# A change to a kernel

A Trainium2 kernel in raw Bass. Each change is traced through the code before it is run; then its result is given, and at the end why.

## The inputs

From the reference program:

~~~python
D_MODEL = 2048
BATCH = 1
SEQ = 256
DEPTH = 1
CHUNK = 64
EPS = 1e-6
S5_GROUPS = 32
S5_GROUP_DIM = 16
S5_WIDTH = S5_GROUPS * S5_GROUP_DIM
S5_STATE = 64
S5_DT_MIN = 1e-3
S5_DT_MAX = 1e-1
HG_HEADS = 6
HG_DK = 128
HG_DV = 128
HG_KEY_WIDTH = HG_HEADS * HG_DK
HG_WIDTH = HG_HEADS * HG_DV
ML_HEADS = 4
ML_DH = 192
ML_WIDTH = ML_HEADS * ML_DH
ML_CONV = 4
MIX_WIDTH = S5_WIDTH + HG_WIDTH + ML_WIDTH
N_BRANCH = 3
FFN_DIM = 5632
FFN_CONV = 3
IN_WIDTHS = (S5_WIDTH,
             HG_KEY_WIDTH, HG_KEY_WIDTH,
             HG_WIDTH, HG_WIDTH,
             ML_WIDTH, ML_WIDTH, ML_WIDTH,
             ML_HEADS, ML_HEADS,
             N_BRANCH * D_MODEL)
IN_TOTAL = 12040
_first_inputs = first_inputs
_narrow_inputs = first_inputs
MLA_HEADS = 8
Q_LORA = 512
KV_LORA = 512
QK_NOPE = 128
QK_ROPE = 64
V_DIM = 128
ROPE_THETA = 10000.0
Q_BLOCK = 128
DIL_HEADS = 8
DIL_DIM = 128
DIL_PATTERNS = ((128, 1), (512, 4), (2048, 16))
DIL_BLOCK = 64
N_BRANCH_2 = 2
def setup_inputs(seed=0):
    out = dict(first_inputs(seed))
    for name, value in second_inputs(seed + 1).items():
        if name != "x":
            out[name + "_2"] = value
    return out
def setup_inputs(seed=0):
    import zlib
    import numpy as np
    out = dict(_drawn_inputs(seed))
    spreads = {}
    factors = {'g_mix_2': 8.0,
     'b_gate_2': 8.0,
     'g_cq_2': 8.0,
     'w_uq_2': 8.0,
     'g_ckv_2': 8.0,
     'w_ukv_2': 6.286,
     'g_q_nope_2': 8.0,
     'g_q_rope_2': 8.0,
     'g_k_nope_2': 8.0,
     'g_k_rope_2': 8.0,
     'g_q_dil_2': 64.0,
     'g_k_dil_2': 64.0,
     'w_o_mla_2': 6.285,
     'g_ffn_2': 29.765}
    for name, (base, spread) in spreads.items():
        noise = np.random.default_rng([zlib.crc32(name.encode()), seed]).standard_normal(out[name].shape)
        drawn = base * np.exp(spread * noise) if base else spread * noise
        out[name] = __import__('jax').numpy.asarray(drawn.astype(out[name].dtype))
    for name, factor in factors.items():
        out[name] = (out[name] * factor).astype(out[name].dtype)
    return out
~~~

## The kernel

This version passes the check below. Parts that the changes do not touch are left out, as marked.

~~~python
from contextlib import ExitStack
import numpy as np
import concourse.bass as bass
from concourse import mybir
F32 = mybir.dt.float32
R32 = mybir.dt.float32r
I32 = mybir.dt.int32
ALU = mybir.AluOpType
ACT = mybir.ActivationFunctionType
AX = mybir.AxisListType
P = 128
T = 256
TB = T // P
D = 2048
KT = D // P
EPS = 1e-6
RING = 4
UNIT = KT * P
AHEAD = 2
S5_TILES = 4
S5_STATES = 16
S5_STEPS = 8
S5_SIDE = 16
S5_ROWS = 32
# ... lines 25 to 33 left out
SPLIT_UP = 34
# ... lines 35 to 52 left out
U0, CX0, F0, O0, Q0, OG0 = 0, 4, 10, 16, 22, 28
M_TILES = 34
PIECES = []
for _h in range(ML):
    _j = 3 * (_h // 2)
    PIECES.append([(_j, 0, 128, 0), (_j + 1, 0, 64, 128)] if _h % 2 == 0
                  else [(_j + 1, 64, 128, 0), (_j + 2, 0, 128, 64)])
# ... lines 60 to 72 stand in the diff
WHOLE2 = 3
SPLIT2 = IN2 + GATES2 + TOKENS2
class Count:
    def __init__(self, sem):
        self.sem, self.base, self.i, self.per, self.k = sem, 0, None, 0, 0
    def add(self, n=1):
        self.k += n
    def value(self):
        if self.i is None or self.per == 0:
            return self.base + self.k
        return self.i * self.per + (self.base + self.k)
    def enter(self, i, per):
        self.base, self.k, self.i, self.per = self.base + self.k, 0, i, per
    def leave(self, rounds):
        assert self.k == self.per, (self.k, self.per)
        self.base, self.k, self.i, self.per = self.base + self.per * rounds, 0, None, 0
class Units:
    def __init__(self, landed, rounded, lowered, consumed, drained):
        self.pos = 0
        self.landed, self.rounded, self.lowered, self.consumed, self.drained = (
            [Count(s) for s in sems] for sems in (landed, rounded, lowered, consumed, drained))
    def next(self, drained=True, split=False):
        s = self.pos % RING
        self.pos += 1
        self.landed[s].add(16)
        before, free = self.consumed[s].value(), self.drained[s].value()
        self.consumed[s].add()
        if split:
            self.rounded[s].add()
            self.lowered[s].add()
        if drained:
            self.drained[s].add()
        return s, self.landed[s].value(), before, self.consumed[s].value(), free
    def enter(self, i, turns=1, drained=1, split=0):
        self.turns = turns
        for counts, per in ((self.landed, 16), (self.rounded, split), (self.lowered, split),
                            (self.consumed, 1), (self.drained, drained)):
            for c in counts:
                c.enter(i, per * turns)
    def leave(self, n):
        self.pos += (n - 1) * self.turns * RING
        for c in self.landed + self.rounded + self.lowered + self.consumed + self.drained:
            c.leave(n)
    def skip(self, n, drained=True, split=False):
        for _ in range(n):
            self.next(drained, split)
    def align(self, slot):
        while self.pos % RING != slot:
            self.pos += 1
    def token_flags(self, odd):
        return [(q < 2) == odd for q in range(RING)]
    def token_banks(self, odd):
        return [(self.pos + q) % RING for q, kept in enumerate(self.token_flags(odd)) if kept]
    def skip_tokens(self, groups, first=False):
        for g in range(groups):
            for kept in self.token_flags((g % 2 == 1) != first):
                self.next(kept, True)
    def all_drained(self):
        return [(c.sem, c.value()) for c in self.drained]
def build(nc, t, out):
    with ExitStack() as ctx:
        def sb(name, shape, dt=F32):
            return ctx.enter_context(nc.sbuf_tensor(name, shape, dt))
        def alias(name, base, shape, at=0, more=0):
            return nc.alloc_sbuf_tensor_at(name, shape, R32, offset=base + at * T * 4 + more)
# ... lines 138 to 140 left out
        hT = sb("hT", [P, KT, T])
# ... lines 142 to 149 left out
        s5c = sb("s5c", [P, 16, S5_STATES])
# ... lines 151 to 156 left out
        ARENA = nc.sbuf_bytes_remaining // 4 // 16 * 16
        arena = sb("arena", [P, ARENA])
        arena_base = nc.sbuf_base - ARENA * 4
        def tiles(at, n):
            assert at + n * T <= ARENA, (at + n * T, ARENA)
            return arena[:, at:at + n * T].rearrange("p (k t) -> p k t", t=T)
# ... lines 163 to 165 left out
        in2_early = alias("in2_early", hT_base, [P, 8, 2, T])
        in2_mid = alias("in2_mid", arena_base, [P, 3, 2, T], 88)
        in2_next = alias("in2_next", arena_base, [P, 1, 2, T], 127)
        in2_late = alias("in2_late", arena_base, [P, KT - LATE, 2, T], 0)
        in2 = [part[:, k] for part, n in ((in2_early, 8), (in2_mid, 3), (in2_next, 1), (in2_late, KT - LATE))
               for k in range(n)]
# ... lines 172 to 178 stand in the diff
        half_low = alias("half_low", ring_base, [P, RING, HALF])
        half_high = alias("half_high", ring_base, [P, RING, HALF], 2 * UNIT // T)
        y2_all, y2_band = alias("y2_all", arena_base, [P, HEADS, T], 0), alias("y2_band", arena_base, [P, HEADS, T], 26)
        y2_low = alias("y2_low", arena_base, [P, 26, T], 0)
        up_early, up_late = alias("up_early", hT_base, [P, 8, 2, T]), alias("up_late", arena_base, [P, 8, 2, T], 78)
        ups = [part[:, k] for part in (up_early, up_late) for k in range(8)]
        acts_both = alias("acts_both", arena_base, [P, 2, FF_TILES, T], 0)
        acts_low, acts_high = acts_both[:, 0], acts_both[:, 1]
        MT = tiles(0, M_TILES)
        VN = arena[:, 34 * T:46 * T].rearrange("p (b h c) -> p b h c", b=TB, c=P)
        W = 94 * T
        CONV, CA, QH, KH = tiles(78 * T, 6), MT[:, CX0:CX0 + 6], tiles(W + 6 * T, 6), tiles(W + 12 * T, 6)
        rows = arena[0:ML, W + 18 * T:W + 24 * T].rearrange("p (k t) -> p k t", t=T)
        MB, TH = tiles(W + 24 * T, 4), tiles(W + 28 * T, 4)
        PM = arena[:, W:W + 6 * T].rearrange("p (h c) -> p h c", h=ML)
        HH, MSQ = CA, QH
        HK, HPR, HX1 = tiles(W, 6), tiles(W + 6 * T, 6), tiles(W + 12 * T, 6)
        HX0, HF, HQ = MT[:, CX0:CX0 + 6], MT[:, F0:F0 + 6], MT[:, Q0:Q0 + 6]
        PD = tiles(W + 18 * T, 6)
# ... lines 198 to 209 stand in the diff
        sum2, square2 = arena[:, 129 * T:130 * T], arena[:, 130 * T:131 * T]
        final_rs, mix2_rs = arena[:, 42 * T:43 * T], arena[:, 43 * T:44 * T]
        in2_rs = arena[:, 44 * T:45 * T]
        P2 = tiles(8 * T, 26)
        VD = arena[:, 34 * T:42 * T].rearrange("p (b h c) -> p b h c", b=TB, c=P)
        G2 = tiles(46 * T, GATES2)
# ... lines 216 to 218 left out
        SQE, MSE, RSE = tiles(78 * T, 8), tiles(86 * T, 1), tiles(87 * T, 1)
        SQ, MS, RS = tiles(94 * T, 8), tiles(102 * T, 8), tiles(110 * T, 8)
        band = tiles(118 * T, 6)
        CQ, CKV, KR = P2[:, 0:4], P2[:, 4:8], P2[:, 8:10]
        QD, KD = P2[:, 10:18], P2[:, 18:26]
        OA = P2[:, 0:8]
        ES = [SQ[:, 0:2], SQ[:, 2:4]]
        PS = [SQ[:, 4:6], SQ[:, 6:8]]
        BS = [RS[:, 4:6], RS[:, 6:8]]
        bank = [ctx.enter_context(nc.psum_tensor(f"bank{i}", [P, 2, T], F32)) for i in range(8)]
        bank_row = [b[:].rearrange("p a t -> p (a t)") for b in bank]
        def sem(name):
            return ctx.enter_context(nc.semaphore(name))
        landed = [sem(f"unit_landed{s}") for s in range(RING)]
        rounded = [sem(f"unit_rounded{s}") for s in range(RING)]
        lowered = [sem(f"unit_lowered{s}") for s in range(RING)]
        consumed = [sem(f"unit_consumed{s}") for s in range(RING)]
        drained = [sem(f"bank_drained{s}") for s in range(RING)]
# ... lines 237 to 245 left out
        norm_mean, norm_rooted, norm_done = sem("norm_mean"), sem("norm_rooted"), sem("norm_done")
        norm_rows, norm_spread = sem("norm_rows_ready"), sem("norm_rows_spread")
        conv_ready, conv_act, qk_ready = sem("ml_conv_ready"), sem("ml_conv_act"), sem("ml_qk_ready")
        if_summed, rows_abs, rows_log, rows_ready, rows_thr = (sem("ml_if_summed"), sem("ml_rows_abs"),
# ... lines 250 to 255 left out
        ml_done = sem("ml_done")
        hg_x, hg_scored, hg_taken, hg_out, hg_kept = (sem("hg_x"), sem("hg_scored"), sem("hg_taken"),
                                                      sem("hg_out"), sem("hg_kept"))
# ... lines 259 to 266 stand in the diff
        h_rounded, h_lowered = sem("h_rounded"), sem("h_lowered")
        half_landed = [sem(f"half_landed{s}") for s in range(RING)]
        half_rounded = [sem(f"half_rounded{s}") for s in range(RING)]
        half_lowered = [sem(f"half_lowered{s}") for s in range(RING)]
        half_consumed = [sem(f"half_consumed{s}") for s in range(RING)]
# ... lines 272 to 289 left out
        def v(name, n=0, rows_=P):
            c = VAT[name] + n
            return vec[0:rows_, c:c + 1]
        def all_tiles(sq, n):
            return [[(ones[:], sq[:, k]) for k in range(n)]]
        def picked(h, part=0):
# ... lines 296 to 329 left out
        def _(sp):
            units = Units(landed, rounded, lowered, consumed, drained)
            gains = VAT["mix_norm"] + KT
            def load_x(g):
                sp.dma_start(xT[:, 4 * g:4 * g + 4], t["xT"][:, 4 * g:4 * g + 4]).then_inc(x_landed[g], 16)
            def load(src, cols=UNIT):
                s, _, before, _, _ = units.next(False)
                if not isinstance(before, int) or before > 0:
                    sp.wait_ge(consumed[s], before)
                sp.dma_start(ring[:, s, 0:cols], src).then_inc(landed[s], 16)
            def stream(src, rounds, cols=UNIT):
                with sp.Fori(0, rounds) as i:
                    units.enter(i, drained=0)
# ... lines 343 to 346 left out
            sp.dma_start(vec[:, 0:gains], t["vec"][:, 0:gains]).then_inc(gain_landed, 16)
# ... lines 348 to 352 left out
            sp.dma_start(vec[:, gains:], t["vec"][:, gains:]).then_inc(vec_landed, 16)
            for j in range(2, RING):
                load(w[j])
            sp.dma_start(cst[:], t["cst"]).then_inc(cst_landed, 16)
            sp.dma_start(pick[:], t["pick"]).then_inc(cst_landed, 16)
            sp.dma_start(w_if[:], t["w_if"]).then_inc(cst_landed, 16)
            sp.dma_start(hmask, t["hmask"]).then_inc(hmask_landed, 16)
# ... lines 360 to 362 left out
            halves = Units(half_landed, half_rounded, half_lowered, half_consumed, drained)
            def load_half(src, cols=HALF, after=None):
                s, _, before, _, _ = halves.next(False)
                if after is None:
                    sp.wait_ge(half_consumed[s], before)
                else:
                    for q in after:
                        sp.wait_ge(consumed[q], units.consumed[q].value())
                sp.dma_start(half_raw[:, s, 0:cols], src).then_inc(half_landed[s], 16)
            def load_gate(c):
                m, n = gate_of(c)
                for half in range(2):
                    load_half(t["w_gates"][KT * m + n][:, half * HALF:(half + 1) * HALF])
            for part in range(2):
                for half in range(2):
                    c = slice(half * 4 * ML_DH, (half + 1) * 4 * ML_DH)
                    load_half(t["w_qk"][part][:, c], 4 * ML_DH, after=[part, part + 2])
            for c in range(19):
# ... lines 381 to 391 stand in the diff
            free[2:] = [c.value() for c in halves.consumed[2:]]
            for half in range(2):
                load_half(t["w_glu"][0][:, half * HALF:(half + 1) * HALF])
            glu = [c.value() for c in halves.consumed[0:2]]
            def load_over(src, after):
                s, _, before, _, _ = units.next(False)
                sp.wait_ge(consumed[s], before)
                for q, n in after:
                    sp.wait_ge(half_consumed[q], n)
                sp.dma_start(ring[:, s], src).then_inc(landed[s], 16)
# ... lines 402 to 417 left out
            sp.dma_start(band, t["band"]).then_inc(band_landed, 16)
# ... lines 419 to 426 left out
            for a, b in stores:
                sp.wait_ge(down_drained[0], 1 + KT // 2 + (b + 1) // 2)
                if b > a + 1 or b % 2 == 0:
                    sp.wait_ge(down_drained[1], 1 + KT // 2 + b // 2)
                sp.dma_start(out[:, a:b], xT[:, a:b]).then_inc(x_stored, 16)
            sp.wait_ge(x_stored, 16 * len(stores))
        @block.tensor
        def _(pe):
            units = Units(landed, rounded, lowered, consumed, drained)
# ... lines 436 to 439 left out
            def mm(o, lhsT, rhs, first=True, last=True):
                return nc.tensor.matmul(o, lhsT, rhs, start=first, stop=last)
# ... lines 442 to 560 left out
            casts = [0]
# ... lines 562 to 627 left out
            halves = Units(half_landed, half_rounded, half_lowered, half_consumed, drained)
            halves.drained = units.drained
            def take_half():
                s, there, _, _, _ = halves.next(False)
                pe.wait_ge(half_landed[s], there)
                return s
            def gate():
                at = (halves.pos + 1) % RING
                free = halves.drained[at].value()
                if free > 0:
                    pe.wait_ge(drained[at], free)
                for half in range(2):
                    s, _, _, _, _ = halves.next(half == 1, True)
                    pe.wait_ge(half_lowered[s], halves.lowered[s].value())
                    for j in range(KT // 2):
                        k, c = KT // 2 * half + j, slice(j * P, (j + 1) * P)
                        mm(bank[at][:, 0], half_high[:, s, c], h_high[:, k], k == 0, False)
                        mm(bank[at][:, 0], half_high[:, s, c], h_low[:, k], False, False)
                        last = mm(bank[at][:, 0], half_low[:, s, c], h_high[:, k], False, k == KT - 1)
                    last.then_inc(half_consumed[s], 1)
            pe.wait_ge(conv_act, 1)
            for part in range(2):
                if part:
                    pe.wait_ge(qk_ready, 1)
                for h in range(ML):
# ... lines 653 to 659 left out
                    if h % 2:
                        last.then_inc(half_consumed[s], 1)
            pe.wait_ge(h_lowered, RING)
# ... lines 663 to 706 left out
            for lvl in range(9):
                pe.wait_ge(hg_x, lvl + 1)
                if lvl:
                    pe.wait_ge(hg_taken, lvl)
# ... lines 711 to 728 left out
            gate()
            sum_squares()
            gate()
# ... lines 732 to 761 stand in the diff
            for f in range(S5_TILES):
                if f % 2 == 0:
                    s = take_half()
                for k in range(S5_TILES):
                    c = (f % 2 * S5_TILES + k) * P
                    last = mm(bank[4 + f // 2][:, f % 2], half_raw[:, s, c:c + P], GA[:, k], k == 0, k == 3)
                if f % 2:
                    last.then_inc(half_consumed[s], 1)
# ... lines 770 to 834 left out
            pe.wait_ge(norm_done, N_CKV + 1)
# ... lines 836 to 843 left out
            def scores(i):
# ... lines 845 to 847 left out
                if h == HEADS:
                    pe.wait_ge(norm_done, N_KD + 1)
                if h == 0:
                    pe.wait_ge(norm_done, N_KN + 1)
# ... lines 852 to 893 left out
            for i in range(2 * HEADS):
                if i + 2 < 2 * HEADS:
                    scores(i + 2)
                if i == 2 * HEADS - 2:
                    first, _, _, _, _ = units.next(split=True)
# ... lines 899 to 931 left out
        def _(act):
            units = Units(landed, rounded, lowered, consumed, drained)
            chain = Count(act_chain)
            norm = [0]
            A = nc.scalar.activation
            def link(ins):
                ins.then_inc(act_chain, 1)
                chain.add()
                act.wait_ge(act_chain, chain.value())
# ... lines 941 to 1030 left out
            def skip(n, turns=1, kept=True):
                units.skip(n * RING * turns, kept)
# ... lines 1033 to 1064 left out
            for j in range(10):
# ... lines 1066 to 1068 left out
                if j == 1:
                    act.wait_ge(vec_landed, 16)
                    c = VAT["log_dt"]
                    A(s5c[:, 0], vec[:, c:c + S5_STATES], ACT.Exp).then_inc(s5_fn, 1)
# ... lines 1073 to 1077 left out
                if j == 9:
                    A(s5c[:, 8], s5c[:, 4], ACT.Sin)
                    A(s5c[:, 9], s5c[:, 6], ACT.Sin).then_inc(s5_fn, 1)
# ... lines 1081 to 1084 left out
            def apply(n, function):
                s, _, _, _, free = units.next()
                act.wait_ge(drained[s], free + 1)
                A(MT[:, n], MT[:, n], function).then_inc(mix_done, 1)
            def applied(at, n, function):
                with act.Fori(0, n) as i:
                    units.enter(i)
                    ahead.enter(i, drained=0, split=1)
# ... lines 1093 to 1103 left out
            halves = Units(half_landed, half_rounded, half_lowered, half_consumed, drained)
            halves.drained = units.drained
            halves_ahead = Units(half_landed, half_rounded, half_lowered, half_consumed, drained)
            halves_ahead.skip(4, False)
            def gate(c):
                halves.next(False, True)
                s, _, _, there, _ = halves.next(True, True)
                act.wait_ge(half_consumed[s], there)
                at = gate_tile(c)
                A(arena[:, at * T:(at + 1) * T], bank[s][:, 0], ACT.Sigmoid).then_inc(drained[s], 1)
            def round_gate():
                for half in range(2):
                    s, there, _, _, _ = halves_ahead.next(False, split=True)
                    act.wait_ge(half_landed[s], there)
                    A(half_high[:, s], half_raw[:, s], ACT.Copy).then_inc(half_rounded[s], 1)
# ... lines 1119 to 1121 left out
            for q in range(RING):
                A(h_high[:, 4 * q:4 * q + 4], hT[:, 4 * q:4 * q + 4], ACT.Copy).then_inc(h_rounded, 1)
# ... lines 1124 to 1126 left out
            for n, (dst, scale) in enumerate(((QH, 1.0), (KH, ML_DH ** -0.5))):
                halves.next(False)
                s, _, _, there, _ = halves.next(False)
                act.wait_ge(half_consumed[s], there)
# ... lines 1131 to 1133 left out
                if n:
                    act.wait_ge(rows_ready, 1)
                    A(rows[:, 5], rows[:, 4], ACT.Exp, scale=-1.0).then_inc(rows_thr, 1)
# ... lines 1137 to 1149 left out
            for h in range(ML):
                act.wait_ge(ml_arg, h + 1)
                A(PM[:, h], PM[:, h], ACT.Exp, scale=-1.0).then_inc(ml_exp, 1)
# ... lines 1153 to 1167 left out
            for j in range(3):
                last = A(HO[:, 2 * j:2 * j + 2], bank[4 + j][:], ACT.Copy)
            link(last)
            square()
            round_gate()
            gate(16)
            root()
# ... lines 1175 to 1197 stand in the diff
                gate(c)
            round_weights(UNIT)
            gate(GATES - 1)
            halves.next(False)
            s, _, _, there, _ = halves.next(False)
            act.wait_ge(half_consumed[s], there)
# ... lines 1204 to 1208 left out
            A(u_high[:], MT[:, U0:U0 + S5_TILES], ACT.Copy).then_inc(y_rounded, 1)
# ... lines 1210 to 1212 left out
            def round_act(n):
                A(acts_high[:, bass.ds(n, 1)], ACTS[:, bass.ds(n, 1)], ACT.Copy).then_inc(acts_rounded, 1)
            def copy_half():
# ... lines 1216 to 1219 left out
                A(xms[:], bank[s][:, 1], ACT.Copy).then_inc(half_copied, 1)
            def pair_round(i, cols, late, first=False):
                for j in range(2):
                    round_weights(cols[2 * j])
                    if first and j == 0:
                        root()
                        act.wait_ge(norm_done, norm[0])
# ... lines 1227 to 1236 left out
            def pair_rounds(first, n, late):
                with act.Fori(0, n) as i:
                    units.enter(i)
                    ahead.enter(i, drained=0, split=1)
# ... lines 1241 to 1247 left out
            def feed_forward():
                half = SPLIT_UP // 2
# ... lines 1250 to 1256 left out
                A(acts_high[:, SPLIT_UP:last], ACTS[:, SPLIT_UP:last], ACT.Copy).then_inc(acts_rounded, 1)
                act.wait_ge(ff_done, acts.value())
                A(acts_high[:, last:], ACTS[:, last:], ACT.Copy).then_inc(acts_rounded, 1)
# ... lines 1260 to 1270 left out
            for u in range(IN2 + GATES2):
# ... lines 1272 to 1288 left out
                if g == 8:
                    act.wait_ge(norm_done, N_CKV + 1)
# ... lines 1291 to 1307 left out
            def four(x, j):
# ... lines 1309 to 1330 left out
            act.wait_ge(norm_done, N_QR + 1)
            def slope(d):
                A(BS[d % 2], band[:, 0:2], ACT.Copy, scale=SLOPES[d]).then_inc(at_bias, 1)
            def exponent(i):
# ... lines 1335 to 1338 left out
                for b in range(TB):
                    if h < HEADS:
                        last = A(e[:, b], bank[SCORES[i % 3]][:, b], ACT.Exp, bias=m[:, 2 + b:3 + b],
                                 scale=192 ** -0.5, accum_out=m[:, 4 + b:5 + b])
# ... lines 1343 to 1347 left out
            def keep(i):
# ... lines 1349 to 1351 left out
                A(high[:, h % HEADS], bank[OUTPUT][:, 0], ACT.Copy).then_inc(y2_rounded, 1)
                A(whole[:, h % HEADS], bank[OUTPUT][:, 0], ACT.Copy).then_inc(at_kept, 1)
# ... lines 1354 to 1360 left out
            for i in range(2 * HEADS):
# ... lines 1362 to 1368 left out
                A(PS[i % 2], bank[TURNED][:], ACT.Copy).then_inc(at_pt, 1)
# ... lines 1370 to 1379 left out
        def _(dve):
            V = nc.vector
            units = Units(landed, rounded, lowered, consumed, drained)
            chain = Count(dve_chain)
            norm = [0]
            M, ADD, SUB, MAX, MIN = ALU.mult, ALU.add, ALU.subtract, ALU.max, ALU.min
            def link(ins):
                ins.then_inc(dve_chain, 1)
                chain.add()
                dve.wait_ge(dve_chain, chain.value())
            def stt(o, a, s, b, op0=M, op1=M, **kw):
                return V.scalar_tensor_tensor(out=o, in0=a, scalar=s, in1=b, op0=op0, op1=op1, **kw)
            def tt(o, a, b, op=M):
                return V.tensor_tensor(o, a, b, op)
            ahead = Units(landed, rounded, lowered, consumed, drained)
            def lower_weights(cols):
                s, _, _, _, _ = ahead.next(False, split=True)
                dve.wait_ge(rounded[s], ahead.rounded[s].value())
                tt(w_low[:, s, 0:cols], ring[:, s, 0:cols], w_high[:, s, 0:cols].bitcast(F32), SUB)\
                    .then_inc(lowered[s], 1)
            def reciprocal_root():
# ... lines 1401 to 1404 left out
                one = n["ms"] is xms
# ... lines 1406 to 1421 left out
            casts = [0]
            def row_factors():
# ... lines 1424 to 1429 left out
                dve.wait_ge(norm_rooted, norm[0])
                link(V.reciprocal(rs, rs))
                link(tt(tmp, ms, rs))
# ... lines 1433 to 1439 stand in the diff
                for s, n in units.all_drained():
                    dve.wait_ge(s, n)
            def skip(n, kept=True):
                units.skip(n * RING, kept)
# ... lines 1444 to 1457 left out
            tt(hT[:, 0:4], hT[:, 0:4], hT[:, 8:12], ADD).then_inc(start_summed, 1)
# ... lines 1459 to 1465 left out
            V.tensor_copy(xtmp[:, 0:1], xrs[:, 0:1]).then_inc(norm_done, 1)
            c = VAT["lam_re"]
            lr, li = vec[:, c:c + S5_STATES], vec[:, c + S5_STATES:c + 2 * S5_STATES]
            dt_, e_, th, kk, r1, kc, r2, mag, sn, cs, den, cr, ci, nci, t1, am1 = (s5c[:, j] for j in range(16))
# ... lines 1470 to 1491 left out
            def s5_angles_shifted():
                reduced(r2, kc, float(np.pi / 2)).then_inc(s5_arg, 1)
                c = VAT["hg_lb"]
                tt(lb[:, 0], vec[:, c:c + HG], vec[:, c:c + HG], SUB).then_inc(lb_arg, 1)
# ... lines 1496 to 1515 left out
            def s5_table(j, k):
# ... lines 1517 to 1521 left out
                re, im = powers[:, 2 * j, :, 0:d], powers[:, 2 * j + 1, :, 0:d]
# ... lines 1523 to 1555 left out
            def empty(u):
# ... lines 1557 to 1559 left out
                tt(MT[:, n], bank[s + RING if u < RING else s][:, 0], xrs[:]).then_inc(drained[s], 1)
            MIX = 46
            for u in range(MIX):
# ... lines 1563 to 1585 left out
                    s5_table((u - 20 - ML_TILES) // 4, (u - 20 - ML_TILES) % 4)
                if u >= MIX - KT:
                    k = u - (MIX - KT)
# ... lines 1589 to 1599 stand in the diff
            link(V.tensor_tensor_scan(rows[:, 1], rows[:, 4], rows[:, 3], 0.0, M, ADD))
# ... lines 1601 to 1611 stand in the diff
                dve.wait_ge(ml_scored, h + 1)
                link(tt(PM[:, h, 0:T], PM[:, h, 0:T], bank[4 + h][:, 0]))
                link(tt(PM[:, h, T:], PM[:, h, T:], bank[4 + h][:, 1, P:]))
# ... lines 1615 to 1620 stand in the diff
                th = TH[:, 2 * j:2 * j + 2]
                link(stt(th, bank[4 + j][:], -1.0, th, M, MAX))
                last = tt(th, bank[4 + j][:], th, MAX)
                if j == 0:
# ... lines 1625 to 1630 stand in the diff
            for h in range(ML):
# ... lines 1632 to 1643 stand in the diff
                    last = stt(HH[p0:p1, k], HH[p0:p1, k], vec[p0:p1, c:c + 1], factor(h)[p0:p1])
# ... lines 1645 to 1650 stand in the diff
            def halves(ap, B):
                return ap.rearrange("p k t -> p (k t)").rearrange("p (n two b) -> p n two b", two=2, b=B)
            def meet(lvl):
                B = 1 << (lvl - 1)
                X = [HX0, HX1][lvl % 2]
                if lvl >= 3:
                    dve.wait_ge(hg_scored, lvl - 1)
# ... lines 1658 to 1666 left out
            for lvl in range(9):
                dve.wait_ge(hg_scored, lvl + 1)
# ... lines 1669 to 1671 left out
                else:
                    m = hmask[:, lvl:lvl + 1].broadcast_to([P, 4, P])
                    for j in range(3):
# ... lines 1675 to 1734 stand in the diff
                    .then_inc(y_lowered, 1)
            for c in range(GATES):
                units.drained[2 * c % RING + 1].add()
            lower_weights(UNIT)
            dve.wait_ge(s5_gate, 1)
            tt(MT[:, U0:U0 + 4], MT[:, U0:U0 + 4], GA).then_inc(s5_done, 1)
            lower_weights(UNIT)
            dve.wait_ge(y_rounded, 3)
            tt(y_low[:, U0:U0 + S5_TILES], MT[:, U0:U0 + S5_TILES], u_high[:].bitcast(F32), SUB).then_inc(y_lowered, 1)
            merges = [0]
            def merge(pair, third, high, low, split):
# ... lines 1746 to 1749 left out
                def lower_merged(n):
                    dve.wait_ge(merged_rounded, KT * base + n + 1)
                    tt(low[:, n], out_sum[:, n], high[:, n].bitcast(F32), SUB).then_inc(merged_lowered, 1)
# ... lines 1753 to 1777 left out
            def lower_raw(n, high, low, gain):
                dve.wait_ge(raw_rounded, KT * raws[0] + n + 1)
                stt(low, xT[:, n], gain, high.bitcast(F32), M, SUB).then_inc(raw_lowered, 1)
# ... lines 1781 to 1807 left out
            def raw_root():
                rs = reciprocal_root()
                V.tensor_copy(xtmp[:, 0:1], rs[:, 0:1]).then_inc(norm_done, 1)
                dve.wait_ge(norm_done, norm[0])
# ... lines 1812 to 1868 left out
            halves = Count(half_copied)
# ... lines 1870 to 2069 left out
            rope(QR[:, 0:2], QR[:, 2:4], 2).then_inc(norm_done, 1)
# ... lines 2071 to 2075 left out
            def lower_output(i):
# ... lines 2077 to 2081 left out
                tt(low, y, high.bitcast(F32), SUB).then_inc(y2_lowered, 1)
# ... lines 2083 to 2130 left out
        def _(pool):
            acts = Count(acts_rounded)
            def lower(low, whole, high):
                return nc.gpsimd.tensor_tensor(low, whole, high.bitcast(F32), ALU.subtract)
            def lower_acts():
                with pool.Fori(0, SPLIT_UP) as i:
                    acts.enter(i, 1)
                    acts.add()
                    pool.wait_ge(acts_rounded, acts.value())
                    c = bass.ds(i, 1)
# ... lines 2141 to 2157 stand in the diff
def kernel(**inputs):
    import concourse.bacc as _bacc
    from concourse.bass_utils import run_bass_kernel_spmd as _run
# ... lines 2161 to 2181 left out
def host_layout(g):
    a = {}
    w = g["w_in"][0]
    at = np.cumsum([0, 512, 768, 768, 768, 768, 768, 768, 768, 4, 4])
# ... lines 2186 to 2193 left out
        for n, (_, lo, hi, e) in enumerate(PIECES[h]):
# ... lines 2195 to 2198 left out
    s5c = np.zeros((P, 2, S5_STATES, S5_ROWS), np.float32)
    for part in range(2):
# ... lines 2201 to 2273 left out
    for lvl in range(1, 8):
        B = 1 << (lvl - 1)
# ... lines 2276 to 2291 left out
~~~

## The check

Each version is built for the chip and then run in the instruction-level simulator with its race detector on. The run must end, and the outputs must be finite and agree with the reference within bounds. A version can fail by a data race, a semaphore race, a deadlock, NaN or inf, wrong values, a read of memory that it has not written, or a refusal by the build. The simulator fills memory that was never written with NaN and refuses most reads of bytes that still belong to an earlier tile.

## Change 1, to the kernel above

~~~diff
--- before.py
+++ after.py
@@ -60,13 +60,13 @@
 HEAD_ORDER = [8, 9, 10, 0, 11, 1, 12, 2, 13, 3, 14, 4, 15, 5, 6, 7]
 IN2, GATES2, TOKENS2 = 26, 32, 8
 GATES, HALF = 48, UNIT // 2
-GATES_FED = 42
+GATES_FED = 44
 def gate_of(c):
-    if c < 12 or 28 <= c < 32:
-        return 0, c if c < 12 else c - 16
-    return (1, c if c < 16 else c - 16) if c < 28 else (2, c - 32)
+    if c < KT:
+        return (0 if c < 4 else 1), c
+    return (2, c - 2 * KT) if c >= 2 * KT else ((1 if c < 20 else 0), c - KT)
 def gate_tile(c):
-    for first, last, at in ((0, 28, 62), (28, 30, 44), (30, 42, 4), (42, 46, 90), (46, 48, 40)):
+    for first, last, at in ((0, 20, 62), (20, 38, 28), (38, 46, 82), (46, 48, 90)):
         if first <= c < last:
             return at + c - first
 GATE_TILE = {gate_of(c): gate_tile(c) for c in range(GATES)}
@@ -172,7 +172,7 @@
         in2_high, in2_low = [x[:, 0] for x in in2], [x[:, 1] for x in in2]
         out_both = alias("out_both", arena_base, [P, 2, KT, T], 46)
         out_high, out_low = out_both[:, 0], out_both[:, 1]
-        y_high, y_low = alias("y_high", arena_base, [P, 12, T], 28), alias("y_low", arena_base, [P, M_TILES, T], 0)
+        y_high, y_low = alias("y_high", arena_base, [P, 12, T], 4), alias("y_low", arena_base, [P, M_TILES, T], 0)
         u_high = alias("u_high", arena_base, [P, S5_TILES, T], 127)
         h_high, h_low = alias("h_high", arena_base, [P, KT, T], 46), alias("h_low", hT_base, [P, KT, T])
         half_raw = ring[:, 0:2].rearrange("p s (q c) -> p (s q) c", c=HALF)
@@ -198,12 +198,13 @@
         PO = arena[:, W + 24 * T:W + 27 * T].rearrange("p (h c) -> p h c", h=HG)
         hmask = arena[:, W + 33 * T:W + 37 * T].bitcast(I32).rearrange("p (l c) -> p l c", l=8)
         HO, HSQ = HX1, HX0
-        SR = tiles(W, S5_STATES)
-        SI = tiles(OG0 * T, S5_STATES)
-        turn_c, turn_s = tiles(W + 16 * T, 4), tiles(W + 20 * T, 4)
+        SR, SI = tiles(W, 4), tiles(W + 4 * T, 4)
+        turns = [(tiles(82 * T, 4), tiles(86 * T, 4))] + [(tiles(W + 16 * T, 4), tiles(W + 20 * T, 4))] * 3
         tmp_r, tmp_i = tiles(W + 24 * T, 4), tiles(W + 28 * T, 4)
         GA = tiles(W + 33 * T, 4)
-        s5_b, s5_c = arena[:, 12 * T:16 * T], arena[:, 90 * T:94 * T]
+        s5_b, s5_c = arena[:, 12 * T:16 * T], arena[:, W + 12 * T:W + 16 * T]
+        c_re, c_im, c_new, c_tmp = (arena[:, a * T:(a + 2) * T].rearrange("p (n c) -> p n c", c=S5_ROWS)
+                                    for a in (106, 108, 102, 104))
         powers = arena[:, 90 * T:94 * T].rearrange("p (j n a) -> p j n a", j=4, a=S5_SIDE)
         ACTS = tiles(0, FF_TILES)
         cv = tiles(127 * T, 4)
@@ -259,8 +260,8 @@
         hg_done = sem("hg_done")
         lb_arg, lb_exp = sem("hg_bound_arg"), sem("hg_bound_exp")
         s5_arg, s5_fn = sem("s5_arg"), sem("s5_function")
-        s5_fed, s5_in, s5_states = sem("s5_fed"), sem("s5_input_kept"), sem("s5_states")
-        s5_scaled, s5_tabled = sem("s5_input_scaled"), sem("s5_turns_made")
+        s5_fed, s5_in, s5_states = sem("s5_fed"), sem("s5_input_turned"), sem("s5_states")
+        s5_c_made = sem("s5_output_matrix_made")
         s5_pre, s5_gelu = sem("s5_pre"), sem("s5_gelu")
         s5_gate, s5_done = sem("s5_gate"), sem("s5_done")
         s5_b_landed, s5_c_landed, s5_out = sem("s5_b_landed"), sem("s5_c_landed"), sem("s5_out")
@@ -381,11 +382,11 @@
                 load_gate(c)
             sp.wait_ge(hg_out, 1)
             sp.dma_start(s5_b, t["s5_b"]).then_inc(s5_b_landed, 16)
-            for c in range(19, GATES_FED - 1):
-                load_gate(c)
-            sp.wait_ge(s5_tabled, S5_TILES)
+            load_gate(19)
+            load_gate(20)
+            sp.wait_ge(norm_done, 3)
             sp.dma_start(s5_c, t["s5_c"]).then_inc(s5_c_landed, 16)
-            for c in range(GATES_FED - 1, GATES - 1):
+            for c in range(21, GATES - 1):
                 load_gate(c)
             free = [c.value() for c in halves.consumed]
             load_gate(GATES - 1)
@@ -732,30 +733,40 @@
             spread_rows()
             gate()
             rows_back()
-            pe.wait_ge(norm_done, 3)
-            pe.wait_ge(s5_b_landed, 16)
-            for f in range(S5_TILES):
+            def s5_feed(f):
+                if f:
+                    pe.wait_ge(s5_in, f)
                 for part in range(2):
                     c = (4 * (f // 2) + 2 * part + f % 2) * P
                     for n in range(4):
                         r = slice(S5_ROWS * n, S5_ROWS * (n + 1))
-                        if f and part == 0:
-                            pe.wait_ge(s5_in, 4 * (f - 1) + n + 1)
-                        last = mm(bank[4 + n][:, part], s5_b[r, c:c + P], MT[r, U0 + f])
-                        if part:
-                            last.then_inc(s5_fed, 1)
+                        last = mm(bank[4 + 2 * part + n // 2][:, n % 2], s5_b[r, c:c + P], MT[r, U0 + f])
+                last.then_inc(s5_fed, 1)
+            def s5_output(f):
+                pe.wait_ge(s5_states, f + 1)
+                if f == 0:
+                    pe.wait_ge(s5_c_made, 1)
+                else:
+                    pe.wait_ge(s5_pre, f)
+                for n in range(4):
+                    o = bank[0][S5_ROWS * n:S5_ROWS * (n + 1)]
+                    mm(o[:, 0], c_new[:, 4 * f + n], SR[:, n])
+                for n in range(4):
+                    o = bank[0][S5_ROWS * n:S5_ROWS * (n + 1)]
+                    mm(o[:, 1], c_new[:, 4 * f + n], tmp_r[:, n], True, False)
+                    mm(o[:, 1], c_im[:, 4 * f + n], SI[:, n], False, False)
+                    last = mm(o[:, 1], c_im[:, 4 * f + n], tmp_i[:, n], False, True)
+                last.then_inc(s5_out, 1)
+            pe.wait_ge(norm_done, 3)
+            pe.wait_ge(s5_b_landed, 16)
+            s5_feed(0)
+            for c in range(19, GATES_FED):
                 gate()
-            for c in range(23, GATES_FED):
-                gate()
-            pe.wait_ge(s5_c_landed, 16)
-            for f in range(S5_TILES):
-                pe.wait_ge(s5_states, f + 1)
-                for part, st in enumerate((SR, SI)):
-                    for n in range(4):
-                        c = (S5_STATES * part + 4 * f + n) * S5_ROWS
-                        o = bank[4 + f][S5_ROWS * n:S5_ROWS * (n + 1), part]
-                        last = mm(o, s5_c[:, c:c + S5_ROWS], st[:, 4 * f + n])
-            last.then_inc(s5_out, 1)
+                if c in (21, 26, 33):
+                    s5_feed({21: 1, 26: 2, 33: 3}[c])
+                if c in (24, 31, 38):
+                    s5_output({24: 0, 31: 1, 38: 2}[c])
+            s5_output(3)
             for c in range(GATES_FED, GATES):
                 gate()
             pe.wait_ge(s5_gelu, 1)
@@ -1175,23 +1186,16 @@
             for c in (17, 18):
                 round_gate()
                 gate(c)
-            for n in range(S5_STATES):
-                act.wait_ge(s5_fed, n + 1)
-                A(SR[:, n], bank[4 + n % 4][:, 0], ACT.Copy, scale=s5c[:, 11, n:n + 1])
-                A(SI[:, n], bank[4 + n % 4][:, 1], ACT.Copy, scale=s5c[:, 11, n:n + 1]).then_inc(s5_scaled, 1)
-                if n % 4 == 3:
-                    round_gate()
-                    gate(19 + n // 4)
-            for c in range(23, GATES_FED):
+            for c in range(19, GATES_FED):
                 round_gate()
                 gate(c)
-            act.wait_ge(s5_out, 1)
+            act.wait_ge(s5_out, S5_TILES)
             act.wait_ge(norm_done, 3)
             for m, at in enumerate((Q0, O0)):
                 A(y_high[:, 6 * m:6 * m + 6], MT[:, at:at + 6], ACT.Copy).then_inc(y_rounded, 1)
             round_gate()
             gate(GATES_FED)
-            act.wait_ge(s5_pre, 1)
+            act.wait_ge(s5_pre, S5_TILES)
             A(GA, GA, ACT.Gelu_apprx_tanh).then_inc(s5_gelu, 1)
             for c in range(GATES_FED + 1, GATES - 1):
                 round_gate()
@@ -1433,7 +1437,6 @@
                 link(tt(tmp, tmp, rs))
                 link(V.tensor_scalar(tmp, tmp, -0.5, 1.5, M, ADD))
                 tt(rs, rs, tmp).then_inc(norm_rows, 1)
-                dve.wait_ge(norm_spread, casts[0])
             def factor(h):
                 return bank[4 + h // 2][:, h % 2]
             def drained_all():
@@ -1589,11 +1592,22 @@
                     stt(hT[:, k], xT[:, k], v("mix_norm", k), xrs[:]).then_inc(h_normed, 1)
             drained_all()
             dve.wait_ge(mix_done, 24)
+            half_units = Units(half_landed, half_rounded, half_lowered, half_consumed, drained)
+            half_units.skip(4, False)
+            def lower_gate():
+                for half in range(2):
+                    s, _, _, _, _ = half_units.next(False, split=True)
+                    dve.wait_ge(half_rounded[s], half_units.rounded[s].value())
+                    tt(half_low[:, s], half_raw[:, s], half_high[:, s].bitcast(F32), SUB).then_inc(half_lowered[s], 1)
             dve.wait_ge(if_summed, 1)
             link(V.tensor_scalar(rows[:, 2], bank[7][0:ML, 0], v("b_ig", 0, ML), None, ADD))
             link(V.tensor_scalar(rows[:, 3], bank[7][32:32 + ML, 0], v("b_fg", 0, ML), None, ADD))
             stt(rows[:, 0], rows[:, 3], -1.0, rows[:, 3], M, MAX).then_inc(rows_abs, 1)
             link(V.tensor_scalar(rows[:, 3], rows[:, 3], 0.0, None, MIN))
+            for q in range(RING):
+                k = slice(4 * q, 4 * q + 4)
+                dve.wait_ge(h_rounded, q + 1)
+                tt(h_low[:, k], hT[:, k], h_high[:, k].bitcast(F32), SUB).then_inc(h_lowered, 1)
             dve.wait_ge(rows_log, 1)
             link(tt(rows[:, 3], rows[:, 3], rows[:, 0], SUB))
             link(V.memset(rows[:, 4], 1.0))
@@ -1601,11 +1615,33 @@
             link(tt(rows[:, 2], rows[:, 2], rows[:, 1], SUB))
             link(V.tensor_tensor_scan(rows[:, 3], rows[:, 2], rows[:, 2], 0.0, MAX, MAX))
             tt(rows[:, 4], rows[:, 1], rows[:, 3], ADD).then_inc(rows_ready, 1)
+            lower_gate()
+            lower_gate()
             dve.wait_ge(qk_ready, 2)
             dve.wait_ge(cast_taken, 1)
             for h in range(ML):
                 V.tensor_scalar(PM[:, h, 0:T], MB[:, h], acol[:, 0, h:h + 1], 0.0, SUB, MAX)
                 V.tensor_scalar(PM[:, h, T:], MB[:, h, P:], acol[:, 1, h:h + 1], 0.0, SUB, MAX).then_inc(ml_arg, 1)
+            lower_gate()
+            def s5_turn(f, part):
+                four = slice(4 * f, 4 * f + 4)
+                size = [P, 4, S5_SIDE, S5_SIDE]
+                lo_c, lo_s = (powers[:, j, four].rearrange("p n (o a) -> p n o a", o=1).broadcast_to(size)
+                              for j in (0, 1))
+                hi_c, hi_s = (powers[:, j, four].rearrange("p n (a o) -> p n a o", o=1).broadcast_to(size)
+                              for j in (2, 3))
+                c4, s4, t4 = (x.rearrange("p n (a b) -> p n a b", b=S5_SIDE) for x in (*turns[f], tmp_i if f else tiles(74 * T, 4)))
+                if part == 0:
+                    link(tt(c4, hi_c, lo_c))
+                    link(tt(t4, hi_s, lo_s))
+                    link(tt(c4, c4, t4, SUB))
+                else:
+                    link(tt(s4, hi_c, lo_s))
+                    link(tt(t4, hi_s, lo_c))
+                    link(tt(s4, s4, t4, ADD))
+            s5_turn(0, 0)
+            s5_turn(0, 1)
+            lower_gate()
             dve.wait_ge(cst_landed, 48)
             for h in range(ML):
                 dve.wait_ge(ml_exp, h + 1)
@@ -1615,6 +1651,7 @@
                 for at in (0, T):
                     last = tt(PM[:, h, at:at + P], PM[:, h, at:at + P], causal)
                 last.then_inc(ml_p, 1)
+            lower_gate()
             dve.wait_ge(cast_taken, 2)
             dve.wait_ge(ml_den, 1)
             for j in range(2):
@@ -1625,6 +1662,7 @@
                     link(last)
             last.then_inc(ml_den_taken, 1)
             dve.wait_ge(ml_den_taken, 1)
+            lower_gate()
             V.reciprocal(TH, TH).then_inc(ml_rden, 1)
             dve.wait_ge(ml_rden, 1)
             dve.wait_ge(ml_num, 1)
@@ -1632,12 +1670,15 @@
                 for k, p0, p1, _ in PIECES[h]:
                     last = tt(HH[p0:p1, k], bank[4 + k // 2][p0:p1, k % 2], TH[p0:p1, h])
             last.then_inc(ml_h, 1)
+            lower_gate()
             for h in range(HG):
                 last = (V.tensor_scalar(HF[:, h], HF[:, h], lb[:, 1, h:h + 1], lb[:, 0, h:h + 1], M, ADD))
             link(last)
             V.tensor_scalar(HK, HF, -1.0, 1.0, M, ADD).then_inc(hg_x, 1)
             V.memset(PD, 0.0)
             row_factors()
+            lower_gate()
+            dve.wait_ge(norm_spread, casts[0])
             for h in range(ML):
                 for k, p0, p1, _ in PIECES[h]:
                     c = VAT["ml_norm"] + k
@@ -1645,6 +1686,7 @@
             link(last)
             tt(MT[:, O0:O0 + 6], HH, MT[:, O0:O0 + 6]).then_inc(norm_done, 1)
             dve.wait_ge(norm_done, 2)
+            lower_gate()
             link(V.memset(HPR, 1.0))
             dve.wait_ge(hg_x, 1)
             dve.wait_ge(hmask_landed, 16)
@@ -1675,60 +1717,73 @@
                         last = V.copy_predicated(PD[:, 2 * j:2 * j + 2].rearrange("p k (b c) -> p (k b) c", c=P), m,
                                                  bank_row[4 + j].rearrange("p (k c) -> p k c", c=P))
                     last.then_inc(hg_taken, 1)
+                if lvl < 8:
+                    lower_gate()
                 if 1 <= lvl <= 6:
                     meet(lvl + 2)
+            lower_gate()
             row_factors()
+            lower_gate()
+            dve.wait_ge(norm_spread, casts[0])
             for h in range(HG):
                 last = stt(HO[:, h], HO[:, h], v("hg_norm", h), factor(h))
             link(last)
             tt(HQ, HO, MT[:, OG0:OG0 + 6]).then_inc(norm_done, 1)
             dve.wait_ge(norm_done, 3)
-            for n in range(S5_STATES):
-                dve.wait_ge(s5_scaled, n + 1)
-                stt(SR[:, n], bank[4 + n % 4][:, 1], nci[:, n:n + 1], SR[:, n], M, ADD)
-                stt(SI[:, n], bank[4 + n % 4][:, 0], ci[:, n:n + 1], SI[:, n], M, ADD).then_inc(s5_in, 1)
-            dve.wait_ge(s5_in, S5_STATES)
-            with dve.Fori(0, S5_TILES) as i:
-                chain.enter(i, 5 + 6 + 1 + 5)
-                four = bass.ds(i * 4, 4)
-                size = [P, 4, S5_SIDE, S5_SIDE]
-                lo_c, lo_s = (powers[:, j, four].rearrange("p n (o a) -> p n o a", o=1).broadcast_to(size)
-                              for j in (0, 1))
-                hi_c, hi_s = (powers[:, j, four].rearrange("p n (a o) -> p n a o", o=1).broadcast_to(size)
-                              for j in (2, 3))
-                c4, s4, t4 = (x.rearrange("p n (a b) -> p n a b", b=S5_SIDE) for x in (turn_c, turn_s, tmp_r))
-                link(tt(c4, hi_c, lo_c))
-                link(tt(t4, hi_s, lo_s))
-                link(tt(c4, c4, t4, SUB))
-                link(tt(s4, hi_c, lo_s))
-                link(tt(t4, hi_s, lo_c))
-                tt(s4, s4, t4, ADD).then_inc(s5_tabled, 1)
-                dve.wait_ge(s5_tabled, i + 1)
-                xr, xi = SR[:, four], SI[:, four]
-                link(tt(tmp_r, turn_s, xr))
-                link(tt(tmp_i, turn_s, xi))
-                link(tt(xr, turn_c, xr))
-                link(tt(xi, turn_c, xi))
-                link(tt(xr, xr, tmp_i, ADD))
-                link(tt(xi, xi, tmp_r, SUB))
+            lower_gate()
+            def s5_output_matrix():
+                re, im = (x.rearrange("p (n o) -> p n o", o=1).broadcast_to([P, S5_STATES, S5_ROWS]) for x in (cr, ci))
+                dve.wait_ge(s5_c_landed, 16)
+                link(tt(c_new, c_re, re))
+                link(tt(c_tmp, c_im, im))
+                link(tt(c_new, c_new, c_tmp, SUB))
+                link(tt(c_tmp, c_re, im))
+                link(tt(c_im, c_im, re))
+                tt(c_im, c_im, c_tmp, ADD).then_inc(s5_c_made, 1)
+            def s5_kept(f):
+                dve.wait_ge(s5_out, f + 1)
+                link(stt(GA[:, f], MT[:, U0 + f], v("s5_d", f), bank[0][:, 0], M, ADD))
+                tt(GA[:, f], GA[:, f], bank[0][:, 1], SUB).then_inc(s5_pre, 1)
+            for f in range(S5_TILES):
+                turn_c, turn_s = turns[f]
+                if f:
+                    s5_kept(f - 1)
+                    s5_turn(f, 0)
+                    lower_gate()
+                    s5_turn(f, 1)
+                    lower_gate()
+                dve.wait_ge(s5_fed, f + 1)
+                for half in range(2):
+                    n = slice(2 * half, 2 * half + 2)
+                    tt(tmp_r[:, n], turn_s[:, n], bank[4 + half][:])
+                    tt(SR[:, n], turn_c[:, n], bank[4 + half][:])
+                    tt(tmp_i[:, n], turn_s[:, n], bank[6 + half][:])
+                    last = tt(SI[:, n], turn_c[:, n], bank[6 + half][:])
+                last.then_inc(s5_in, 1)
+                dve.wait_ge(s5_in, f + 1)
+                lower_gate()
+                link(tt(SR, SR, tmp_i, ADD))
+                link(tt(SI, SI, tmp_r, SUB))
+                if f == 0:
+                    s5_output_matrix()
                 for n in range(4):
-                    m = mag[:, bass.ds(i * 4 + n, 1)].broadcast_to([P, T])
-                    one = bass.ds(i * 4 + n, 1)
-                    for o, x in ((tmp_r, SR), (tmp_i, SI)):
-                        last = V.tensor_tensor_scan(o[:, n], m, x[:, one].rearrange("p k t -> p (k t)"), 0.0, M, ADD)
+                    m = mag[:, 4 * f + n:4 * f + n + 1].broadcast_to([P, T])
+                    V.tensor_tensor_scan(tmp_r[:, n], m, SR[:, n], 0.0, M, ADD)
+                    last = V.tensor_tensor_scan(tmp_i[:, n], m, SI[:, n], 0.0, M, ADD)
+                    if n == 1:
+                        lower_gate()
                 link(last)
-                link(tt(xr, turn_c, tmp_r))
-                link(tt(xi, turn_s, tmp_r))
-                link(tt(tmp_r, turn_s, tmp_i))
-                link(tt(xr, xr, tmp_r, SUB))
-                link(tt(tmp_i, turn_c, tmp_i))
-                tt(xi, xi, tmp_i, ADD).then_inc(s5_states, 1)
-            chain.leave(S5_TILES)
-            dve.wait_ge(s5_out, 1)
-            for f in range(S5_TILES):
-                link(stt(GA[:, f], MT[:, U0 + f], v("s5_d", f), bank[4 + f][:, 0], M, ADD))
-                last = tt(GA[:, f], GA[:, f], bank[4 + f][:, 1], SUB)
-            last.then_inc(s5_pre, 1)
+                lower_gate()
+                link(tt(SR, turn_c, tmp_r))
+                link(tt(SI, turn_s, tmp_r))
+                tt(tmp_r, turn_s, tmp_i)
+                lower_gate()
+                tt(tmp_i, turn_c, tmp_i).then_inc(s5_states, 1)
+                if f > 1:
+                    lower_gate()
+            s5_kept(S5_TILES - 1)
+            for c in range(GATES_FED, GATES):
+                lower_gate()
             for m, at in enumerate((Q0, O0)):
                 dve.wait_ge(y_rounded, m + 1)
                 tt(y_low[:, at:at + 6], MT[:, at:at + 6], y_high[:, 6 * m:6 * m + 6].bitcast(F32), SUB)\
@@ -2141,17 +2196,6 @@
                     lower(acts_low[:, c], ACTS[:, c], acts_high[:, c]).then_inc(acts_lowered, 1)
                 acts.leave(SPLIT_UP)
                 acts.add(2)
-            halves = Units(half_landed, half_rounded, half_lowered, half_consumed, drained)
-            halves.skip(4, False)
-            pool.wait_ge(if_summed, 1)
-            for q in range(RING):
-                pool.wait_ge(h_rounded, q + 1)
-                lower(h_low[:, 4 * q:4 * q + 4], hT[:, 4 * q:4 * q + 4], h_high[:, 4 * q:4 * q + 4])\
-                    .then_inc(h_lowered, 1)
-            for c in range(2 * GATES):
-                s, _, _, _, _ = halves.next(False, split=True)
-                pool.wait_ge(half_rounded[s], halves.rounded[s].value())
-                lower(half_low[:, s], half_raw[:, s], half_high[:, s]).then_inc(half_lowered[s], 1)
             lower_acts()
             lower_acts()
 _OUT = (P, KT, T)
~~~

### Trace

1. The diff, in order.
- Constants: `GATES_FED` 42 to 44. `gate_of` and `gate_tile` are remapped: c 0..19 to tiles 62..81, 20..37 to 28..45, 38..45 to 82..89, 46..47 to 90..91.
- `y_high` moves from tiles 28..39 to 4..15.
- S5 buffers: `SR` 94..97, `SI` 98..101, `turns[0]` 82..89, other turns 110..117, `c_new` 102..103, `c_tmp` 104..105, `c_re`/`c_im` 106..109.
- Semaphores: `s5_scaled` and `s5_tabled` go, `s5_c_made` comes.
- SP: `s5_c` is loaded after gate 20 and `norm_done` 3.
- PE: `s5_feed` (banks 4..7) and `s5_output` (bank 0) are interleaved with gates 19..43.
- ACT: the input scaling goes; waits become `s5_out` 4 and `s5_pre` 4.
- DVE: the `norm_spread` wait leaves `row_factors`; `lower_gate`, `s5_turn`, `s5_output_matrix`, `s5_kept` and a new S5 loop come in.
- Pool: lowering of `h_low` and of the gate halves is removed.

2. Tile remapping. `out_low` covers 62..77, and tile 62+c for c < 16 still holds a gate of column n = c. The other gates occupy 28..45 and 78..91. `y_low` writes 0..3 and 16..27, and `y_high` holds 4..15, so these do not overlap. Is OG at 28..33 overwritten early? Gate 20 is the first writer there, and PE executes `pe.wait_ge(norm_done, 3)` before gate 19; the last OG read carries that increment. `turns[0]` at 82..89 is overwritten from gate 38, which PE issues after `s5_output(0)` has waited for `s5_states` 1. Gates 46 and 47 over `powers` come after `s5_states` 4. All close.

3. Early turn table. `s5_turn(0, ·)` writes 82..89 and uses 74..77 as scratch. CONV covers 78..83; DVE has passed `dve.wait_ge(qk_ready, 2)`. Gates 12..15 write 74..77, but cannot run until DVE lowers them later. Other tenants of those tiles would stand in omitted lines.

4. S5 arithmetic. The new input rotation gives SR = c·br + s·bi and SI = c·bi − s·br, as before. The factor cr + i·ci is constant in time, so it can move to the output: `c_new` = c_re·cr − c_im·ci and `c_im` = c_im·cr + c_re·ci. Column 0 gives c_new·(c·r); column 1 gives c_new·(s·i) + c_im·(s·r) + c_im·(c·i). Their difference is the old y. Each DVE read of a fresh DVE result has a `link` or a wait. `tt(tmp_r, turn_s, tmp_i)` followed by the in-place `tmp_i` write is a write after a read, with no wait on that read between them. Values close.

5. `s5_feed` banks. `r = slice(32*n, ...)` gives row tile n, and `bank[4 + 2 * part + n // 2][:, n % 2]` puts n = 0 and n = 1 in one bank, over all 128 partitions. The old code used `bank[4 + n]`, one bank per row tile. The Trainium skill's PSUM page says that writes from different row tiles of one tiling mode into one bank and quadrant raise a collision, error 1004 at four or more columns. Here there are 256 columns and no wait between them. This is a real hardware hazard. Whether the simulator models collisions between two writes of the same engine is not stated.

6. Gate numbering on PE. The old tail had 4 + 19 + 6 = 29 gates; the new has 25 + 4 = 29. With 48 gates, 19 (c = 0..18) precede the tail in both. ACT agrees: it runs 17 and 18, then starts at `range(19, GATES_FED)`. So the loop's c is the true gate index. At c = 24, `gate()` runs first and only then `s5_output(0)`.

7. `lower_gate` calls on DVE, in program order:
- after `rows_ready`: 2
- after the `ml_arg` loop: 3
- after `s5_turn(0, 1)`: 4
- before `cast_taken` 2: 5
- before the reciprocal: 6
- after `ml_h`: 7
- after the first `row_factors`: 8
- after `norm_done` 2: 9
- levels 0..7: 17
- after the level loop: 18
- after the second `row_factors`: 19
- after `norm_done` 3: 20
- f = 0: after `s5_in` 21, in the scan at n == 1 22, after the scan 23, after `tt(tmp_r, turn_s, tmp_i)` 24

The line `if f > 1: lower_gate()` adds nothing for f = 0. Further, f = 1 adds 6 (30), f = 2 adds 7 (37), f = 3 adds 7 (44), and the tail adds 4 (48). The total equals `GATES`, so the count is complete. `lower_gate` is defined only in the diff, so no omitted unchanged line calls it.

8. Do the second `row_factors` and its neighbours progress? Before gate 16, ACT rounds gate 17. Counting backward from gate 47, which has no new round before it, shows rounding to be one gate ahead. DVE has lowered 16 at level 7 and lowers 17 after level 8, so PE gates 16 and 17 can run and `root()` follows. DVE lowers 18 after `norm_rows`, before waiting for `norm_spread`, so the last gate before `rows_back()` can run. This part closes.

9. Does the S5 loop progress? After f = 0, DVE has lowered gates 0..23. The next trip begins with `s5_kept(0)`, whose first line is `dve.wait_ge(s5_out, f + 1)`, here 1. The only increment to 1 is `last.then_inc(s5_out, 1)` in `s5_output(0)`, behind PE gate 24.

10. PE gate 24 in numbers. Four w_qk halves come first, so it takes halves 52 and 53, slots 0 and 1. Slot 0 receives one lowering per even gate. The w_qk halves add no `lowered` count, since `take_half` uses `next(False)`. Gate 24 is the thirteenth even gate, so `pe.wait_ge(half_lowered[s], halves.lowered[s].value())` waits for 13. DVE has given 12 (gates 0, 2, ..., 22). The thirteenth is its 25th `lower_gate`, after `s5_kept(0)` and `s5_turn(1, 0)`.

11. Could another engine supply it? The Pool loop that used to increment `half_lowered` is deleted, and ACT only increments `half_rounded`. Neither queue can pass its wait: DVE waits for `s5_out` 1, and PE for `half_lowered[0]` 13. ACT then stops in `gate(24)`, and SP soon after on `half_consumed`.

12. Other trips, for completeness. `s5_kept(1)` would come with 30 lowered while `s5_output(1)` sits behind gate 31, which needs 32; `s5_kept(2)` has 37 against gate 38, which needs 39. `s5_kept(3)` has 44 against gate 43 and closes. The feeds close: feed 1 needs 22 of 26, feed 2 27 of 32, feed 3 34 of 39.

13. Weighing. The circular wait at `s5_kept(0)` and gate 24 follows from printed lines and holds on every schedule. The row-tile bank sharing in `s5_feed(0)` comes earlier in the program and is a hazard on the chip, but its detection in the check is uncertain. The forecast is a hang, with PE and DVE waiting on each other.

Verdict before the run: it deadlocks (chance of passing: 4 in 100).

### Result

The version failed with a data race.

~~~text
PsumBankConflict: PSUM bank conflict (core 0): PE WRITE(bank4) and the earlier PE WRITE(bank4) both use PSUM bank 4, partitions 0-31, and nothing orders them: the earlier instruction is PE instruction #3081 and engine PE is only synchronized with PE instructions through #3032. PSUM collision: two Tensor Engine matmuls from different row tiles (stationary operands at SBUF partitions 0 and 32, tiling mode 32x128) write the same PSUM bank quadrant (partitions 0-127 and 0-127) without ordering. The PE array runs different row tiles of one tiling mode concurrently; on trn2 this is NRT error 1004 (PSUM_COLLISION) at 4 or more fp32 columns per matmul and silently wrong sums at 1-2 columns.
Prior Instruction I-3196 :  PE Matmult wait:S[s5_b_landed]>=16 out=[dt.float32@bank4_set:[[512, 128], [1, 256]]] in=[dt.float32@arena_set:[[33744, 32], [1, 256]], dt.float32@arena_set+3072:[[33744, 32], [1, 128]]] start_tensor_calc=True stop_tensor_calc=True tile_size=(32, 128) tile_position=(0, 0) 
Current Instruction I-3197 :  PE Matmult out=[dt.float32@bank4_set+256:[[512, 128], [1, 256]]] in=[dt.float32@arena_set+1079808:[[33744, 32], [1, 256]], dt.float32@arena_set+1082880:[[33744, 32], [1, 128]]] start_tensor_calc=True stop_tensor_calc=True tile_size=(32, 128) tile_position=(32, 0) 
~~~

## Trying a fix

Step 5 found it: I-3196 is row tile 0 and I-3197 row tile 32, both part 0 of `s5_feed(0)`, both writing bank 4 unordered. Each row tile needs its own bank. The circular waits of steps 9 to 12 need outputs behind gates 23, 29 and 36.

~~~diff
--- before.py
+++ after.py
@@ -741,5 +741,5 @@
                     for n in range(4):
                         r = slice(S5_ROWS * n, S5_ROWS * (n + 1))
-                        last = mm(bank[4 + 2 * part + n // 2][:, n % 2], s5_b[r, c:c + P], MT[r, U0 + f])
+                        last = mm(bank[4 + n][:, part], s5_b[r, c:c + P], MT[r, U0 + f])
                 last.then_inc(s5_fed, 1)
             def s5_output(f):
@@ -765,6 +765,6 @@
                 if c in (21, 26, 33):
                     s5_feed({21: 1, 26: 2, 33: 3}[c])
-                if c in (24, 31, 38):
-                    s5_output({24: 0, 31: 1, 38: 2}[c])
+                if c in (23, 29, 36):
+                    s5_output({23: 0, 29: 1, 36: 2}[c])
             s5_output(3)
             for c in range(GATES_FED, GATES):
@@ -1754,10 +1754,9 @@
                     lower_gate()
                 dve.wait_ge(s5_fed, f + 1)
-                for half in range(2):
-                    n = slice(2 * half, 2 * half + 2)
-                    tt(tmp_r[:, n], turn_s[:, n], bank[4 + half][:])
-                    tt(SR[:, n], turn_c[:, n], bank[4 + half][:])
-                    tt(tmp_i[:, n], turn_s[:, n], bank[6 + half][:])
-                    last = tt(SI[:, n], turn_c[:, n], bank[6 + half][:])
+                for n in range(4):
+                    tt(tmp_r[:, n], turn_s[:, n], bank[4 + n][:, 0])
+                    tt(SR[:, n], turn_c[:, n], bank[4 + n][:, 0])
+                    tt(tmp_i[:, n], turn_s[:, n], bank[4 + n][:, 1])
+                    last = tt(SI[:, n], turn_c[:, n], bank[4 + n][:, 1])
                 last.then_inc(s5_in, 1)
                 dve.wait_ge(s5_in, f + 1)
~~~

Banks 4 to 7 now each serve one row tile, and the DVE reads follow that layout. Gates 23, 29 and 36 need 24, 30 and 37 lowerings, exactly what DVE has given before `s5_kept(0)`, `s5_kept(1)` and `s5_kept(2)`. No lowering before `s5_states` needs a gate behind the waiting output. The main risk is a tenant of bank 0 or of a moved tile in left-out lines, first reached after the old failure. Chance of passing: 82 in 100.

The patched version passed the check.

The run confirms that the three edits together pass the check; the patched version was not run on a chip. The bank edit, with its matching reads, cures the collision, since each row tile keeps a bank of its own. Moving the outputs cures the circular waits by count, though no run tested that hunk alone. Given up are the paired-bank reads, now sixteen smaller DVE operations instead of eight in each of the four trips of the S5 loop, and one or two gates between feed and output.

## Why change 1 failed

The deciding rule is in the message and in the Trainium skill's PSUM page: matmuls from different row tiles of one tiling mode can run at once and must not write one bank quadrant unordered. Disjoint columns do not help. With outputs 256 columns wide, a chip would be harmed too. Before the change, `bank[4 + n][:, part]` gave each row tile its own bank, which protected these lines.

The trace in hindsight. Step 5 left open "Whether the simulator models collisions between two writes of the same engine", and step 13 then ranked the hazard below the hang, its detection "uncertain". The check's outcome list names data races but not bank conflicts; the result shows that the simulator does model this conflict and reports it as a data race. Step 5 had already shown that no wait separates the two writes, and step 13 that `s5_feed(0)` comes earlier in the program than the hang. The conflict is therefore met on every schedule, before gate 24.

The forecast in step 13 and the verdict, that this version would end in a hang, were wrong about what the check would report. The hang of steps 9 to 12 was never reached by a run. By the printed counts it stands in the failing version. The patched version does not have it, because the first three outputs now stand behind gates that DVE has already lowered when it waits for them.

To carry over. When small-K matmuls at different start partitions get new output banks, list bank against row tile: two row tiles of one tiling mode in one bank quadrant with no wait or explicit drain between them is a race, even on one engine and at disjoint columns. Rank it by program position against any later hang.
